# A change to a kernel

A Trainium2 kernel in Tile. Each change is traced through the code before it is run; then its result is given, and at the end why.

## The inputs

From the reference program:

~~~python
D_MODEL = 1024
BATCH = 1
SEQ = 512
DEPTH = 1
MEM_LEN = 256
POOL_WINDOWS = (2, 4, 8, 16)
POOL_GROUPS = 4
POOL_GROUP_DIM = D_MODEL // 8
POOL_DIM = POOL_GROUPS * POOL_GROUP_DIM
MLA_HEADS = 8
QK_NOPE_DIM = 128
QK_ROPE_DIM = 64
V_HEAD_DIM = 128
Q_LORA_RANK = 384
KV_LORA_RANK = 256
MLA_V_DIM = MLA_HEADS * V_HEAD_DIM
ROPE_THETA = 10000.0
Q_BLOCK = 128
XATTN_HEADS = 4
XATTN_HEAD_DIM = 128
XATTN_DIM = XATTN_HEADS * XATTN_HEAD_DIM
N_BRANCHES = 3
IN_SPLIT_SIZES = (POOL_DIM, Q_LORA_RANK, KV_LORA_RANK, QK_ROPE_DIM, XATTN_DIM, N_BRANCHES * D_MODEL)
D_IN = sum(IN_SPLIT_SIZES)
N_GROUPS = 4
EXPERTS_PER_GROUP = 8
N_EXPERTS = N_GROUPS * EXPERTS_PER_GROUP
TOP_K = 2
D_EXPERT = D_MODEL // 4
MOE_BLOCK = 128
RMS_EPS = 1e-6
NEG_INF = -1e30
kernel_name = "hybrid_pool_mla_memxattn_hmoe"
~~~

## The kernel

This version passes the check below. Parts that the changes do not touch are left out, as marked.

~~~python
from contextlib import ExitStack
import numpy as np
import concourse.bass as bass
import concourse.tile as tile
from concourse import mybir
from concourse._compat import with_exitstack
F32 = mybir.dt.float32
F32R = mybir.dt.float32r
BF16 = mybir.dt.bfloat16
I32 = mybir.dt.int32
AF = mybir.ActivationFunctionType
OP = mybir.AluOpType
AX = mybir.AxisListType.X
PSUM = bass.MemoryType.PSUM
DRAM = bass.MemoryType.DRAM
T = 512
D = 1024
MEM = 256
KD = 8
HEADS = 8
XHEADS = 4
WINDOWS = (2, 4, 8, 16)
NG = 4
EPG = 8
NE = 32
DE = 256
CAP = 64
EPS = 1e-6
# ... lines 29 to 36 stand in the diff
    nc = tc.nc
    v, s, g, pe = nc.vector, nc.scalar, nc.gpsimd, nc.tensor
    def pool(name, **kw):
        return tc.tile_pool(name=name, bufs=1, reuse_waits="tile", **kw)
    opened = []
    class Scope:
        def __init__(self, name, **kw):
            self.cm = pool(name, **kw)
            self.p = self.cm.__enter__()
            opened.append(self)
        def close(self):
            self.cm.__exit__(None, None, None)
            opened.remove(self)
    cst = Scope("cst").p
    U = Scope("u").p
    G2s = Scope("g2")
    G2 = G2s.p
    G1s = Scope("g1", side="right")
    G1 = G1s.p
    dram = Scope("dram", space=DRAM).p
    PAs = Scope("pa", space=PSUM)
    PA = PAs.p
    n = [0]
    def nm(b):
        n[0] += 1
        return f"{b}{n[0]}"
    def ut(dt=F32, shape=(128, 512)):
        return U.tile(list(shape), dt, tag="u", name=nm("u"), bufs=25)
    def gt(dt=F32, shape=(128, 512)):
        return G1.tile(list(shape), dt, tag="g", name=nm("g"), bufs=36)
    def mt(dt=F32, shape=(128, 512)):
        return G2.tile(list(shape), dt, tag="m", name=nm("m"), bufs=6)
    def rt(dt=F32, shape=(128, 1024)):
        return U.tile(list(shape), dt, tag="r", name=nm("r"), bufs=3)
# ... lines 71 to 167 stand in the diff
    c1 = 6.28125
    c2 = 2029.0 / 2 ** 20
# ... lines 170 to 177 stand in the diff
        v.scalar_tensor_tensor(t, m, -c1, ang, op0=OP.mult, op1=OP.add)
        v.scalar_tensor_tensor(t, m, -c2, t, op0=OP.mult, op1=OP.add)
        v.scalar_tensor_tensor(t, m, -c3, t, op0=OP.mult, op1=OP.add)
        if quarter:
            g.tensor_scalar(t, t, float(np.pi / 2), 0.0, op0=OP.add, op1=OP.add)
# ... lines 183 to 214 stand in the diff
        v.tensor_tensor(cur[:, :e], cur[:, :e], K[:, C_CNT + 16 * gi:C_CNT + 16 * gi + e], op=OP.mult)
# ... lines 216 to 483 stand in the diff
    L = R1[:, :, 0:36]
    for t in range(4):
        v.scalar_tensor_tensor(L[:, t], lgs[t][:, 0:36], r2[:, t:t + 1], brb, op0=OP.mult, op1=OP.add)
    sm = cst.tile([128, 16, 4], F32, name="sm")
    def bc(x, *shape):
        while len(x.shape) < len(shape):
            x = x.unsqueeze(len(x.shape))
# ... lines 491 to 494 left out
        v.tensor_reduce(mx, x, axis=AX, op=OP.max)
        v.tensor_tensor(tmp, x, bc(mx, 128, 4, w), op=OP.is_equal)
        v.scalar_tensor_tensor(tmp, tmp, -100.0, row(c, w), op0=OP.mult, op1=OP.add)
        v.tensor_reduce(ix, tmp, axis=AX, op=OP.min)
        v.tensor_tensor(dst, tmp, bc(ix, 128, 4, w), op=OP.is_equal)
# ... lines 500 to 510 left out
    A2 = R2[:, :, 96:128]
    t32 = R1[:, :, 64:96]
    first_max(A1, Le, t32, sm[:, 2], sm[:, 3], C_IO32, 32)
    v.scalar_tensor_tensor(Le, A1, NEG, Le, op0=OP.mult, op1=OP.add)
    first_max(A2, Le, t32, sm[:, 4], sm[:, 5], C_IO32, 32)
    Ab = ut(BF16, (128, 4, 32))
    v.tensor_tensor(Ab, A1, A2, op=OP.add)
# ... lines 518 to 525 stand in the diff
    v.tensor_tensor(t4, Lg, bc(sm[:, 0], 128, 4, 4), op=OP.subtract)
    s.activation(t4, t4, AF.Exp)
    v.tensor_reduce(sm[:, 6], t4, axis=AX, op=OP.add)
    v.tensor_tensor(sm[:, 7], sm[:, 4], sm[:, 2], op=OP.subtract)
    s.activation(sm[:, 8], sm[:, 7], AF.Exp)
    v.scalar_tensor_tensor(sm[:, 9], sm[:, 8], 1.0, sm[:, 6], op0=OP.add, op1=OP.mult)
    v.reciprocal(sm[:, 10], sm[:, 9])
# ... lines 533 to 542 left out
    v.scalar_tensor_tensor(Rw, A2, float(T), Rw, op0=OP.mult, op1=OP.add)
# ... lines 544 to 546 left out
        return x.rearrange("p t (a b) -> p t a b", b=2)
    v.tensor_copy(I6[:, :, :, :, 0], pairs(Rw))
    v.tensor_copy(I6[:, :, :, :, 1], pairs(Wd))
    v.tensor_tensor(I6[:, :, :, :, 2], pairs(Wd), I6[:, :, :, :, 1].bitcast(F32), op=OP.subtract)
    v.tensor_copy(INF[:, :, :, 6], bc(tok, 128, 4, 16))
    v.tensor_copy(INF[:, :, :, 7], bc(r2, 128, 4, 16))
    v.tensor_tensor(INF[:, :, :, 8], bc(r2, 128, 4, 16), INF[:, :, :, 7].bitcast(F32), op=OP.subtract)
# ... lines 554 to 563 stand in the diff
    toks = K[:, C_TOKS:C_TOKS + 128].unsqueeze(1).broadcast_to([128, 4, 128])
    def pair(cd, inf, wts, scatter):
        P = ut(F32R, (128, 4, 2, CAP))
        v.tensor_tensor(P, iota, cd.unsqueeze(3).broadcast_to([128, 4, 2, CAP]), op=OP.is_equal)
        P2 = P.rearrange("p t a b -> p t (a b)")
        ips = bank(PC, "inf", 1, (128, 10))
        for t in range(4):
# ... lines 571 to 594 left out
        gu = bank(PC, "gu", 1)
# ... lines 596 to 602 left out
        tp = bank(PC, "at", 1, (128, 2, 128))
# ... lines 604 to 622 left out
        yh, yl = rt(F32R), rt(F32R)
        for hf in range(2):
            hs = slice(hf * 512, (hf + 1) * 512)
# ... lines 626 to 629 left out
        PT = ut(F32R, (128, 4, 128))
        v.tensor_tensor(PT, toks, tk.unsqueeze(2).broadcast_to([128, 4, 128]), op=OP.is_equal)
        for t in range(4):
            for hf in range(2):
                hs = slice(hf * 512, (hf + 1) * 512)
                cb = bank(PC, "cb", 1)
                pe.matmul(cb, lhsT=PT[:, t], rhs=yh[:, hs], start=True, stop=False)
                pe.matmul(cb, lhsT=PT[:, t], rhs=yl[:, hs], start=False, stop=True)
                dst = ACC[:, t].rearrange("p a b -> p (a b)")[:, hs]
                v.tensor_tensor(dst, dst, cb, op=OP.add)
    NP = NE // 2
    for p in range(NP):
# ... lines 642 to 648 stand in the diff
                    yt = rt()
                    nc.sync.dma_start(yt, Y[b * T + t * 128:b * T + (t + 1) * 128])
                    dst = ACC[:, t].rearrange("p a b -> p (a b)")
                    g.tensor_tensor(dst, dst, yt, op=OP.add)
    with tc.If(nc.values_load(flag[0:1, 0:1], min_val=0, max_val=1) > 0):
        cdd = dram.tile([NP, 128, 4, 2], F32, name="cdd")
        ind = dram.tile([NP, 128, 4, 10], F32, name="ind")
# ... lines 656 to 658 left out
        with tc.For_i(0, NP, 1) as p:
# ... lines 660 to 666 left out
            for b in range(2):
                gu = W1.tile([128, KD, 2 * DE], F32, tag="gua", name=nm("gu"), bufs=3)
                wd = W1.tile([128, 2, D], F32, tag="wda", name=nm("wd"), bufs=3)
                src = a["w_e"].rearrange("(q two) p f -> q two p f", two=2)[bass.ds(p, 1), b].rearrange("a p f -> p (a f)")
# ... lines 671 to 682 left out
        s.activation(junk, x, AF.Square, accum_out=fs[:, 2 * t:2 * t + 1])
# ... lines 684 to 686 left out
    while opened:
        opened[-1].close()
def score_blocks(t, i):
    b = t[:, 128 * i:128 * i + 128]
    return bass.AP(tensor=b.tensor, offset=b.offset, ap=[list(b.ap[0]), [384, i + 1], [1, 128]])
def layout(i):
    f = lambda x: np.ascontiguousarray(x)
    c = np.zeros((128, C_END), np.float32)
# ... lines 695 to 702 stand in the diff
    c[:, C_IO4:C_IO4 + 4] = np.arange(4)
    c[:, C_IO32:C_IO32 + 32] = np.arange(32)
    c[:, C_TOKID:C_TOKID + 4] = ar[:, None] + 128 * np.arange(4)
    half = np.arange(0, 64, 2, dtype=np.float32) / np.float32(64)
    invf = np.float32(1.0) / (np.float32(10000.0) ** half).astype(np.float32)
    c[:, C_INVF] = np.tile(invf, 4)
    c[:, C_SGN] = np.tile(np.repeat(np.array([-1.0, 1.0]), 32), 2)
    for gi, w in enumerate(WINDOWS):
        c[:, C_CNT + 16 * gi:C_CNT + 16 * (gi + 1)] = np.float32(w) / np.minimum(np.arange(16) + 1, w).astype(np.float32)
    def cols(x, m):
        return x.reshape(m, 128).T
    p = np.concatenate([cols(i["mix_norm_g"], 8), cols(i["mem_norm_g"], 8), cols(i["q_norm_g"], 3), cols(i["kv_norm_g"], 2),
                        cols(i["pool_scale"], 4), cols(i["gate_b"], 24), cols(i["ffn_norm_g"], 8)], axis=1)
    def ktile(w):
        return w.reshape(-1, 128, w.shape[1]).transpose(1, 0, 2)
    def mtiles(w, m):
        k = w.shape[0] // 128
        return f(w.reshape(k, 128, m, 128).transpose(2, 1, 0, 3).reshape(m, 128, k * 128))
    w = i["w_in"][0]
# ... lines 722 to 728 stand in the diff
    gu = gu.transpose(0, 2, 1, 3).reshape(NE, 128, 4096)
# ... lines 730 to 735 stand in the diff
        "positions": f(i["positions"].reshape(1, T)),
        "w_in": mtiles(order, 38),
# ... lines 738 to 746 stand in the diff
        "w_r": f(np.concatenate([ktile(i["w_router_group"][0]), ktile(i["w_router_expert"][0])], axis=2)),
        "b_r": f(np.concatenate([i["b_router_group"][0], i["b_router_expert"][0]]).reshape(1, 36)),
        "w_e": f(np.concatenate([gu, wd], axis=2)),
        "final_g": f(i["final_norm_g"].reshape(1, D)),
    }
def kernel(**inputs):
    import concourse.bacc as bacc
# ... lines 754 to 762 left out
~~~

## The check

Each version is built for the chip and then run in the instruction-level simulator with its race detector on. The run must end, and the outputs must be finite and agree with the reference within bounds. A version can fail by a data race, a semaphore race, a deadlock, NaN or inf, wrong values, a read of memory that it has not written, or a refusal by the build. The simulator fills memory that was never written with NaN and refuses most reads of bytes that still belong to an earlier tile. Tile gives a tile its slot at its first write; tiles of one tag take their slots in the order in which the code first writes them, while other ready work may be reordered; a deadlock over slots is found when the kernel is built. The race detector takes semaphore waits and drains, with what follows from them, as order. Queue order serves between TensorE's matmuls and transposes, except in the row-tile case below; on another engine it does not order a compute instruction's write after an earlier compute instruction's read, whatever the distance. It also counts as data races, when nothing orders them, two engines on one PSUM bank and 32-partition quadrant, reads included; two matmuls from different row tiles of one tiling mode into one bank and quadrant; and two Pool instructions in which different Q7 cores both read or both write the same 16 partitions, the cores being counted from each operand's start partition. A wait on an engine's compute instruction covers its earlier compute instructions. Most reads of SBUF or PSUM bytes last written under another tensor's name are refused, padding included.

## Change 1, to the kernel above

~~~diff
--- before.py
+++ after.py
@@ -29,8 +29,9 @@
 BIG = 1024.0
 NEG = -1e30
 PE_PAIRS = 4
-C_IDENT, C_ONES, C_MASK, C_TRI, C_IOTA1, C_TOKS = 0, 128, 256, 384, 512, 640
-C_IO4, C_IO32, C_TOKID, C_TILE, C_INVF, C_SGN, C_CNT, C_END = 768, 772, 804, 808, 812, 813, 814, 878
+C_IDENT, C_ONES, C_IOTA1, C_TOKS, C_IO4, C_IO32 = 0, 128, 256, 384, 512, 516
+C_TOKID, C_TILE, C_INVF, C_SGN, C_CNT, C_END = 548, 552, 556, 557, 558, 622
+B_IDENT, B_ONES, B_MASK, B_TRI = 0, 128, 256, 384
 P_MIX, P_MEM, P_Q, P_KV, P_PS, P_GB, P_FFN, P_END = 0, 8, 16, 19, 21, 25, 49, 57
 @with_exitstack
 def trunk_and_moe(ctx, tc, a, out):
@@ -71,97 +72,179 @@
     def bank(p, tag, bufs, shape=(128, 512)):
         return p.tile(list(shape), F32, tag=tag, name=nm(tag), bufs=bufs)
     def mmb():
-        return bank(PA, "mm", 3)
+        return bank(PA, "mm", 4)
     K = cst.tile([128, C_END], F32, name="K")
-    nc.sync.dma_start(K, a["consts"])
     PR = cst.tile([128, P_END], F32, name="PR")
-    nc.sync.dma_start(PR, a["params"])
     KB = cst.tile([128, 512], BF16, name="KB")
     ident = K[:, C_IDENT:C_IDENT + 128]
     ones = K[:, C_ONES:C_ONES + 128]
     eps = cst.tile([128, 1], F32, name="eps")
-    g.memset(eps, EPS)
     wr = cst.tile([128, KD, 36], F32, name="wr")
     brb = cst.tile([128, 36], F32, name="brb")
+    sync = nc.sync
     def sub_lo(lo, x, hi, eng):
         eng.tensor_tensor(lo, x, hi.bitcast(F32), op=OP.subtract)
-    def split(hi, lo, x, eng=None):
-        s.copy(hi, x)
-        sub_lo(lo, x, hi, eng or v)
-    wcount = [0]
-    def wload(src, cols):
-        raw = rt()
-        nc.sync.dma_start(raw[:, :cols], src)
-        hi = G2.tile([128, 1024], F32R, tag="wh", name=nm("wh"), bufs=2)
-        lo = G2.tile([128, 1024], F32R, tag="wl", name=nm("wl"), bufs=2)
-        s.copy(hi[:, :cols], raw[:, :cols])
-        wcount[0] += 1
-        sub_lo(lo[:, :cols], raw[:, :cols], hi[:, :cols], g if wcount[0] % 2 else v)
-        return hi, lo
+    def split(hi, lo, x, eng=None, scale=None):
+        if scale is None:
+            s.copy(hi, x)
+            sub_lo(lo, x, hi, eng or v)
+        else:
+            s.activation(hi, x, AF.Copy, scale=scale)
+            v.scalar_tensor_tensor(lo, x, scale, hi.bitcast(F32), op0=OP.mult, op1=OP.subtract)
+    def rsqrt(dst, ms, inv):
+        s.activation(dst, ms, AF.Sqrt, bias=eps[:, 0:1], scale=inv)
+        v.reciprocal(dst, dst)
+    chunks = [("w_in", c, 1024) for c in range(6)]
+    chunks += [("pool_w", None, 512)] + [("w_in", c, 1024) for c in range(6, 10)]
+    chunks += [("w_mk", c, 1024) for c in range(4)] + [("w_mv", c, 1024) for c in range(4)]
+    chunks += [("w_in", c, 1024) for c in range(10, 14)]
+    chunks += [("w_in", 14 + b * 8 + d, 1024) for b in (1, 0, 2) for d in range(KD)]
+    chunks += [("w_bpm", d, 1024) for d in range(KD)]
+    chunks += [("w_r_", 0, 384), ("w_v", 0, 512), ("w_qk", 0, 640)]
+    for h in range(HEADS):
+        if h + 1 < HEADS:
+            chunks.append(("w_qk", h + 1, 640))
+        if h < 6:
+            chunks.append(("w_v", (h + 1) // 2, 512) if h % 2 else ("w_r_", h // 2 + 1, 384))
+    chunks += [("w_bl", d, 1024) for d in range(KD)] + [("w_o", d, 1024) for d in range(KD)]
+    LD = 3
+    class Stream:
+        raw, done, at = {}, {}, 0
+        nload = nsplit = 0
+        def load(self, upto):
+            while self.nload < min(upto, len(chunks)):
+                name, i, cols = chunks[self.nload]
+                r = rt()
+                sync.dma_start(r[:, :cols], a[name] if i is None else a[name][i])
+                self.raw[self.nload] = r
+                self.nload += 1
+        def split(self, upto):
+            while self.nsplit < min(upto, len(chunks)):
+                c = self.nsplit
+                cols = chunks[c][2]
+                r = self.raw.pop(c)
+                hi = G2.tile([128, 1024], F32R, tag="wh", name=nm("wh"), bufs=3)
+                lo = G2.tile([128, 1024], F32R, tag="wl", name=nm("wl"), bufs=3)
+                s.copy(hi[:, :cols], r[:, :cols])
+                sub_lo(lo[:, :cols], r[:, :cols], hi[:, :cols], v if c % 3 == 0 else g)
+                self.done[c] = (hi, lo)
+                self.nsplit += 1
+        def use(self, name, i, ahead=1):
+            c = self.at
+            assert chunks[c][:2] == (name, i), (chunks[c], name, i)
+            self.at += 1
+            self.split(c + 1 + ahead)
+            self.load(self.nsplit + LD)
+            return self.done.pop(c)
+    WS = Stream()
     def mm3(ps, terms, start=True, stop=True):
         m = len(terms)
         for i, (lh, ll, rh, rl) in enumerate(terms):
             pe.matmul(ps, lhsT=lh, rhs=rh, start=start and i == 0, stop=False)
             pe.matmul(ps, lhsT=lh, rhs=rl, start=False, stop=False)
+        for i, (lh, ll, rh, rl) in enumerate(terms):
             pe.matmul(ps, lhsT=ll, rhs=rh, start=False, stop=stop and i == m - 1)
-    def rsqrt(dst, ms, inv):
-        s.activation(dst, ms, AF.Sqrt, bias=eps[:, 0:1], scale=inv)
-        v.reciprocal(dst, dst)
-    xh, xl, sqs = [], [], []
-    acc = None
+    def kterms(w, rhs, n=KD, base=0):
+        return [(w[0][:, (base + k) * 128:(base + k + 1) * 128], w[1][:, (base + k) * 128:(base + k + 1) * 128], rhs[k][0], rhs[k][1])
+                for k in range(n)]
+    late = []
+    def defer(n, f):
+        late.append([n, f])
+    def tick():
+        for e in late:
+            e[0] -= 1
+        for e in [e for e in late if e[0] <= 0]:
+            late.remove(e)
+            e[1]()
+    order = tc.manual_schedule()
+    order.__enter__()
+    sync.dma_start(PR, a["params"])
+    g.memset(eps, EPS)
+    xs, acc, acc2 = [], None, None
+    sqs = []
     for k in range(KD):
         xr = mt()
-        nc.sync.dma_start(xr, a["xT"][:, k])
+        sync.dma_start(xr, a["xT"][:, k])
+        if k == 0:
+            WS.load(1)
+        if k == 4:
+            WS.load(2)
         h, l = ut(F32R), ut(F32R)
         gk = PR[:, P_MIX + k:P_MIX + k + 1]
-        s.activation(h, xr, AF.Copy, scale=gk)
-        v.scalar_tensor_tensor(l, xr, gk, h.bitcast(F32), op0=OP.mult, op1=OP.subtract)
+        split(h, l, xr, scale=gk)
+        if k == 0:
+            WS.split(1)
+        xs.append((h, l))
         sq = gt()
-        s.activation(sq, xr, AF.Square)
-        if acc is None:
-            acc = sq
+        if k % 2:
+            s.activation(sq, xr, AF.Square)
+            if acc is None:
+                acc = sq
+            else:
+                v.tensor_tensor(acc, acc, sq, op=OP.add)
         else:
-            v.tensor_tensor(acc, acc, sq, op=OP.add)
-        xh.append(h)
-        xl.append(l)
-    ps = bank(PA, "st", 1)
-    pe.matmul(ps, lhsT=ones, rhs=acc, start=True, stop=True)
+            g.tensor_tensor(sq, xr, xr, op=OP.mult)
+            if acc2 is None:
+                acc2 = sq
+            else:
+                sqs.append(sq)
+    sync.dma_start(K, a["consts"])
+    for sq in sqs:
+        v.tensor_tensor(acc2, acc2, sq, op=OP.add)
+    v.tensor_tensor(acc, acc, acc2, op=OP.add)
     rx = gt()
-    rsqrt(rx, ps, 1.0 / D)
-    s.copy(KB[:, 0:512], K[:, 0:512])
-    nc.sync.dma_start(wr, a["w_r"])
-    nc.sync.dma_start(brb, a["b_r"].broadcast_to([128, 36]))
+    def unit(name, i, rhs):
+        w = WS.use(name, i)
+        ps = mmb()
+        mm3(ps, kterms(w, rhs))
+        tick()
+        return ps
     def inproj(c):
-        hi, lo = wload(a["w_in"][c], 1024)
-        ps = mmb()
-        mm3(ps, [(hi[:, k * 128:(k + 1) * 128], lo[:, k * 128:(k + 1) * 128], xh[k], xl[k]) for k in range(KD)])
-        return ps
-    def scaled(c, alloc):
-        ps = inproj(c)
+        return unit("w_in", c, xs)
+    def scaled(ps, alloc, eng=None):
         z = alloc()
         v.tensor_tensor(z, ps, rx, op=OP.mult)
         return z
-    def latent(cs, gcol):
-        zs = [scaled(c, gt) for c in cs]
-        st = bank(PA, "st", 1)
-        for i, z in enumerate(zs):
-            sq = mt()
-            s.activation(sq, z, AF.Square)
-            pe.matmul(st, lhsT=ones, rhs=sq, start=i == 0, stop=i == len(zs) - 1)
+    def latent_start(pss):
+        zs = [scaled(ps, gt) for ps in pss]
+        sq = []
+        for z in zs:
+            q = mt()
+            s.activation(q, z, AF.Square)
+            sq.append(q)
+        return zs, sq
+    def latent_end(st, gcol, res):
+        zs, sq = st
+        ps = mmb()
+        for i, q in enumerate(sq):
+            pe.matmul(ps, lhsT=ones, rhs=q, start=i == 0, stop=i == len(sq) - 1)
         r = mt()
-        rsqrt(r, st, 1.0 / (128 * len(zs)))
-        res = []
+        rsqrt(r, ps, 1.0 / (128 * len(zs)))
         for i, z in enumerate(zs):
             v.scalar_tensor_tensor(z, z, PR[:, gcol + i:gcol + i + 1], r, op0=OP.mult, op1=OP.mult)
             h, l = gt(F32R), gt(F32R)
             split(h, l, z, g)
             res.append((h, l))
-        return res
-    ckv = latent((0, 1), P_KV)
-    cq = latent((2, 3, 4), P_Q)
+    p0 = inproj(0)
+    p1 = inproj(1)
+    ps = mmb()
+    pe.matmul(ps, lhsT=ones, rhs=acc, start=True, stop=True)
+    rsqrt(rx, ps, 1.0 / D)
+    kb = mt()
+    sync.dma_start(kb, a["consts_b"])
+    s.copy(KB, kb)
+    sync.dma_start(wr, a["w_r"])
+    sync.dma_start(brb, a["b_r"].broadcast_to([128, 36]))
+    ckv, cq = [], []
+    p2 = inproj(2)
+    lkv = latent_start((p0, p1))
+    p3 = inproj(3)
+    p4 = inproj(4)
+    latent_end(lkv, P_KV, ckv)
+    lq = latent_start((p2, p3, p4))
     pos = mt(I32)
-    nc.sync.dma_start(pos, a["positions"].broadcast_to([128, T]))
-    ang = mt()
+    sync.dma_start(pos, a["positions"].broadcast_to([128, T]))
+    ang = gt()
     v.tensor_copy(ang, pos)
     v.tensor_scalar(ang, ang, K[:, C_INVF:C_INVF + 1], None, op0=OP.mult)
     TWO_PI = 2.0 * np.pi
@@ -170,8 +253,9 @@
     c3 = float(TWO_PI - c1 - c2)
     MAGIC = 12582912.0
     PI_LO = 3.1415925
+    sgn = K[:, C_SGN:C_SGN + 1]
     tabs = []
-    for quarter in (1, 0):
+    def table(quarter):
         t, m = gt(), mt()
         g.tensor_scalar(m, ang, 1.0 / TWO_PI, 0.25 * quarter, op0=OP.mult, op1=OP.add)
         g.tensor_scalar(m, m, MAGIC, -MAGIC, op0=OP.add, op1=OP.add)
@@ -183,32 +267,49 @@
         g.tensor_scalar(t, t, PI_LO, -PI_LO, op0=OP.min, op1=OP.max)
         s.activation(t, t, AF.Sin)
         tabs.append(t)
+    table(1)
+    table(0)
     cos, sin = tabs
-    sgn = K[:, C_SGN:C_SGN + 1]
     v.tensor_scalar(sin, sin, sgn, None, op0=OP.mult)
-    def rope(x, src):
-        b = mt()
+    def rope_a(src):
+        x, b = mt(), mt()
         for q in range(4):
             o = (q ^ 1) * 32
             s.copy(b[q * 32:(q + 1) * 32], src[o:o + 32])
         v.tensor_tensor(x, src, cos, op=OP.mult)
         g.tensor_tensor(b, b, sin, op=OP.mult)
         g.tensor_tensor(x, x, b, op=OP.add)
-    kr = scaled(5, mt)
-    krr = mt()
-    rope(krr, kr)
+        return x
+    p5 = inproj(5)
+    latent_end(lq, P_Q, cq)
+    kr = scaled(p5, mt)
     K2, kl = gt(F32R), gt(F32R)
-    split(K2, kl, krr)
-    pw = wload(a["pool_w"], 512)
-    yp = []
+    split(K2, kl, rope_a(kr))
+    ms = []
+    macc = [None]
+    def mem_prep(k2):
+        mr = mt(F32, (128, 2, MEM))
+        sync.dma_start(mr, a["memT"][:, 2 * k2:2 * k2 + 2])
+        h, l = ut(F32R, (128, 2, MEM)), ut(F32R, (128, 2, MEM))
+        for j in range(2):
+            split(h[:, j], l[:, j], mr[:, j], scale=PR[:, P_MEM + 2 * k2 + j:P_MEM + 2 * k2 + j + 1])
+            ms.append((h[:, j], l[:, j]))
+        sq = mt()
+        s.activation(sq, mr.rearrange("p a b -> p (a b)"), AF.Square)
+        if macc[0] is None:
+            macc[0] = sq
+        else:
+            g.tensor_tensor(macc[0], macc[0], sq, op=OP.add)
+    yp = [None] * 4
+    pw = WS.use("pool_w", None)
     for gi, w in enumerate(WINDOWS):
-        u = scaled(6 + gi, mt)
+        u = scaled(inproj(6 + gi), mt)
         cur = u
         d = 1
         while d < w:
             nx = mt()
-            g.tensor_tensor(nx[:, d:], cur[:, d:], cur[:, :T - d], op=OP.add)
-            v.tensor_copy(nx[:, :d], cur[:, :d])
+            v.tensor_tensor(nx[:, d:], cur[:, d:], cur[:, :T - d], op=OP.add)
+            g.tensor_copy(nx[:, :d], cur[:, :d])
             cur = nx
             d *= 2
         e = w - 1
@@ -216,268 +317,412 @@
         v.scalar_tensor_tensor(cur, cur, 1.0 / w, u, op0=OP.mult, op1=OP.subtract)
         h, l = mt(F32R), mt(F32R)
         split(h, l, cur, g)
-        ps = mmb()
-        sl = slice(gi * 128, (gi + 1) * 128)
-        mm3(ps, [(pw[0][:, sl], pw[1][:, sl], h, l)])
-        sc = PR[:, P_PS + gi:P_PS + gi + 1]
-        h, l = gt(F32R), gt(F32R)
-        s.activation(h, ps, AF.Copy, scale=sc)
-        v.scalar_tensor_tensor(l, ps, sc, h.bitcast(F32), op0=OP.mult, op1=OP.subtract)
-        yp.append((h, l))
-    mh, ml = [], []
-    acc = None
-    for k2 in range(4):
-        mr = mt(F32, (128, 2, MEM))
-        nc.sync.dma_start(mr, a["memT"][:, 2 * k2:2 * k2 + 2])
-        h, l = gt(F32R, (128, 2, MEM)), gt(F32R, (128, 2, MEM))
+        def mix(gi=gi, h=h, l=l):
+            ps = mmb()
+            sl = slice(gi * 128, (gi + 1) * 128)
+            mm3(ps, [(pw[0][:, sl], pw[1][:, sl], h, l)])
+            yh, yl = gt(F32R), gt(F32R)
+            split(yh, yl, ps, scale=PR[:, P_PS + gi:P_PS + gi + 1])
+            yp[gi] = (yh, yl)
+        defer(1, mix)
+        mem_prep(gi)
+    g.tensor_tensor(macc[0][:, :MEM], macc[0][:, :MEM], macc[0][:, MEM:], op=OP.add)
+    rm = gt()
+    rmp = cst.tile([128, 2], F32, name="rmp")
+    def mem_norm():
+        st = mmb()
+        pe.matmul(st[:, :MEM], lhsT=ones, rhs=macc[0][:, :MEM], start=True, stop=True)
+        rsqrt(rm[:, :MEM], st[:, :MEM], 1.0 / D)
+        st = mmb()
         for j in range(2):
-            gk = PR[:, P_MEM + 2 * k2 + j:P_MEM + 2 * k2 + j + 1]
-            s.activation(h[:, j], mr[:, j], AF.Copy, scale=gk)
-            v.scalar_tensor_tensor(l[:, j], mr[:, j], gk, h[:, j].bitcast(F32), op0=OP.mult, op1=OP.subtract)
-            mh.append(h[:, j])
-            ml.append(l[:, j])
-        sq = mt()
-        s.activation(sq, mr.rearrange("p a b -> p (a b)"), AF.Square)
-        if acc is None:
-            acc = sq
-        else:
-            g.tensor_tensor(acc, acc, sq, op=OP.add)
-    g.tensor_tensor(acc[:, :MEM], acc[:, :MEM], acc[:, MEM:], op=OP.add)
-    st = bank(PA, "st", 1)
-    pe.matmul(st[:, :MEM], lhsT=ones, rhs=acc[:, :MEM], start=True, stop=True)
-    rm = gt()
-    rsqrt(rm[:, :MEM], st[:, :MEM], 1.0 / D)
-    rmp = cst.tile([128, 2], F32, name="rmp")
-    st = bank(PA, "st", 1)
-    for j in range(2):
-        pe.matmul(st[:, j:j + 1], lhsT=acc[:, j * 128:(j + 1) * 128], rhs=ones[:, 0:1], start=True, stop=True)
-    rsqrt(rmp, st[:, 0:2], 1.0 / D)
+            pe.matmul(st[:, j:j + 1], lhsT=macc[0][:, j * 128:(j + 1) * 128], rhs=ones[:, 0:1], start=True, stop=True)
+        rsqrt(rmp, st[:, 0:2], 1.0 / D)
     km = []
     for h_ in range(XHEADS):
-        hi, lo = wload(a["w_mk"][h_], 1024)
+        w = WS.use("w_mk", h_)
         ps = mmb()
-        mm3(ps[:, :MEM], [(hi[:, k * 128:(k + 1) * 128], lo[:, k * 128:(k + 1) * 128], mh[k], ml[k]) for k in range(KD)])
+        mm3(ps[:, :MEM], kterms(w, ms))
+        if h_ == 0:
+            tick()
+            mem_norm()
         t = mt()
         v.tensor_tensor(t[:, :MEM], ps[:, :MEM], rm[:, :MEM], op=OP.mult)
         kk = gt(F32R)
-        s.copy(kk[:, :MEM], t[:, :MEM])
-        sub_lo(kk[:, MEM:], t[:, :MEM], kk[:, :MEM], v)
+        split(kk[:, :MEM], kk[:, MEM:], t[:, :MEM])
         km.append(kk)
     vps = [mmb(), mmb()]
     for c in range(4):
-        hi, lo = wload(a["w_mv"][c], 1024)
+        w = WS.use("w_mv", c)
         for j in range(2):
             js = slice(j * 128, (j + 1) * 128)
-            mm3(vps[j], [(mh[2 * c + i][:, js], ml[2 * c + i][:, js], hi[:, i * 512:(i + 1) * 512], lo[:, i * 512:(i + 1) * 512])
+            mm3(vps[j], [(ms[2 * c + i][0][:, js], ms[2 * c + i][1][:, js], w[0][:, i * 512:(i + 1) * 512], w[1][:, i * 512:(i + 1) * 512])
                          for i in range(2)], start=c == 0, stop=c == 3)
     vm = []
     for j in range(2):
         h, l = gt(F32R), gt(F32R)
-        s.activation(h, vps[j], AF.Copy, scale=rmp[:, j:j + 1])
-        v.scalar_tensor_tensor(l, vps[j], rmp[:, j:j + 1], h.bitcast(F32), op0=OP.mult, op1=OP.subtract)
+        split(h, l, vps[j], scale=rmp[:, j:j + 1])
         vm.append((h, l))
-    def softmax(S, w, scale):
+    xq = []
+    for h_ in range(XHEADS):
+        z = scaled(inproj(10 + h_), mt)
+        h, l = ut(F32R), ut(F32R)
+        split(h, l, z, scale=128.0 ** -0.5)
+        xq.append((h, l))
+    def softmax(S, w):
         st4 = cst.tile([128, 4], F32, tag="st4", name=nm("st4"), bufs=6)
-        v.reduce_max(st4[:, 0:1], S[:, :w], axis=AX)
-        v.tensor_scalar(st4[:, 1:2], st4[:, 0:1], -scale, None, op0=OP.mult)
+        v.reduce_max(st4[:, 0:1], S[:, :w], axis=AX, negate=True)
         P = mt()
-        s.activation(P[:, :w], S[:, :w], AF.Exp, bias=st4[:, 1:2], scale=scale, accum_out=st4[:, 2:3])
-        v.reciprocal(st4[:, 3:4], st4[:, 2:3])
-        g.tensor_scalar(P[:, :w], P[:, :w], st4[:, 3:4], 1.0, op0=OP.mult, op1=OP.mult)
-        return P
+        s.activation(P[:, :w], S[:, :w], AF.Exp, bias=st4[:, 0:1], accum_out=st4[:, 1:2])
+        def finish():
+            v.reciprocal(st4[:, 2:3], st4[:, 1:2])
+            g.tensor_scalar(P[:, :w], P[:, :w], st4[:, 2:3], 1.0, op0=OP.mult, op1=OP.mult)
+        return P, finish
     def ptile():
-        return G2.tile([128, 1664], F32R, tag="pt", name=nm("pt"), bufs=3)
+        return G2.tile([128, 1664], F32R, tag="pt", name=nm("pt"), bufs=2)
+    G1big = cst.tile([128, KD, T], F32, tag="acc", name="g1big", bufs=1)
+    gates = [[None] * KD for _ in range(3)]
+    gext = []
+    def gate_alloc(b, d):
+        if b == 1:
+            return G1big[:, d]
+        if b == 0 or d == 0:
+            return ut()
+        if d <= 5:
+            return gt()
+        if not gext:
+            gext.append(ptile())
+        return gext[0][:, (d - 6) * 512:(d - 5) * 512].bitcast(F32)
+    sig = []
+    def gate_units():
+        for b in (1, 0, 2):
+            for d in range(KD):
+                w = WS.use("w_in", 14 + b * 8 + d)
+                ps = mmb()
+                tm = kterms(w, xs)
+                for k, (lh, ll, rh, rl) in enumerate(tm):
+                    pe.matmul(ps, lhsT=lh, rhs=rh, start=k == 0, stop=False)
+                    pe.matmul(ps, lhsT=lh, rhs=rl, start=False, stop=False)
+                    if k == 5:
+                        yield
+                for k, (lh, ll, rh, rl) in enumerate(tm):
+                    pe.matmul(ps, lhsT=ll, rhs=rh, start=False, stop=k == KD - 1)
+                t = gate_alloc(b, d)
+                v.tensor_tensor(t, ps, rx, op=OP.mult)
+                gates[b][d] = t
+                c = P_GB + b * 8 + d
+                f = (lambda t=t, c=c: s.activation(t, t, AF.Sigmoid, bias=PR[:, c:c + 1]))
+                if sig is not None and mem_busy[0]:
+                    sig.append(f)
+                else:
+                    f()
+                yield
+    mem_busy = [True]
+    GU = gate_units()
+    def fill():
+        next(GU, None)
+        tick()
+    zero = rt()
+    g.memset(zero, 0.0)
+    Y = dram.tile([2 * T, D], F32, name="Y")
+    for i in range(8):
+        sync.dma_start(Y[i * 128:(i + 1) * 128], zero)
     ym = []
     for h_ in range(XHEADS):
-        z = scaled(10 + h_, mt)
-        qh, ql = gt(F32R), gt(F32R)
-        split(qh, ql, z, g)
+        qh, ql = xq[h_]
         ph, pl = ptile(), ptile()
+        Ps = []
         for i in range(4):
             S = bank(PA, "s", 2)
             qs = slice(i * 128, (i + 1) * 128)
             mm3(S[:, :MEM], [(qh[:, qs], ql[:, qs], km[h_][:, :MEM], km[h_][:, MEM:])])
-            P = softmax(S, MEM, 128.0 ** -0.5)
+            P, fin = softmax(S, MEM)
+            Ps.append(P)
+            defer(1, fin)
+            if i % 2:
+                fill()
+        for i in range(4):
+            qs = slice(i * 128, (i + 1) * 128)
             tp = bank(PA, "tp", 2, (128, 4, 128))
             for j in range(2):
-                pe.transpose(tp[:, j], P[:, j * 128:(j + 1) * 128], ident)
+                pe.transpose(tp[:, j], Ps[i][:, j * 128:(j + 1) * 128], ident)
             dh = ph[:, :1024].rearrange("p (j q) -> p j q", j=2)[:, :, qs]
             dl = pl[:, :1024].rearrange("p (j q) -> p j q", j=2)[:, :, qs]
-            s.copy(dh, tp[:, 0:2])
-            sub_lo(dl, tp[:, 0:2], dh, v)
+            split(dh, dl, tp[:, 0:2])
+            if i % 2:
+                fill()
         ps = mmb()
         hs = slice(h_ * 128, (h_ + 1) * 128)
         mm3(ps, [(vm[j][0][:, hs], vm[j][1][:, hs], ph[:, j * T:(j + 1) * T], pl[:, j * T:(j + 1) * T]) for j in range(2)])
         h, l = gt(F32R), gt(F32R)
         split(h, l, ps)
         ym.append((h, l))
-    zero = rt()
-    g.memset(zero, 0.0)
-    Y = dram.tile([2 * T, D], F32, name="Y")
-    for i in range(8):
-        nc.sync.dma_start(Y[i * 128:(i + 1) * 128], zero)
-    G1big = cst.tile([128, KD, T], F32, tag="acc", name="g1big", bufs=1)
-    gates = [[None] * KD for _ in range(3)]
-    for b in (0, 2, 1):
-        for d in range(KD):
-            if b == 1:
-                t = G1big[:, d]
-            elif b == 2 and d >= 1:
-                t = gt()
-            else:
-                t = ut()
-            ps = inproj(14 + b * 8 + d)
-            v.tensor_tensor(t, ps, rx, op=OP.mult)
-            c = P_GB + b * 8 + d
-            s.activation(t, t, AF.Sigmoid, bias=PR[:, c:c + 1])
-            gates[b][d] = t
-    part = []
+        fill()
+    mem_busy[0] = False
+    for f in sig:
+        f()
+    for _ in GU:
+        tick()
+    part = gates[0]
     for d in range(KD):
-        hi, lo = wload(a["w_bpm"][d], 1024)
+        w = WS.use("w_bpm", d)
         res = []
         for j, y in enumerate((yp, ym)):
             ps = mmb()
-            mm3(ps, [(hi[:, (4 * j + k) * 128:(4 * j + k + 1) * 128], lo[:, (4 * j + k) * 128:(4 * j + k + 1) * 128], y[k][0], y[k][1])
-                     for k in range(4)])
+            mm3(ps, kterms(w, y, 4, 4 * j))
             res.append(ps)
-        p = ut()
-        v.tensor_tensor(p, res[0], gates[0][d], op=OP.mult)
-        t = mt()
-        v.tensor_tensor(t, res[1], gates[2][d], op=OP.mult)
-        g.tensor_tensor(p, p, t, op=OP.add)
-        part.append(p)
+        v.tensor_tensor(part[d], res[0], part[d], op=OP.mult)
+        v.tensor_tensor(gates[2][d], res[1], gates[2][d], op=OP.mult)
+        g.tensor_tensor(part[d], part[d], gates[2][d], op=OP.add)
+        gates[2][d] = None
     scale = 192.0 ** -0.5
-    yb = []
-    for hp in range(HEADS // 2):
-        wq = wload(a["w_uqn"][hp], 768)
-        wq2 = wload(a["w_uqr"][hp], 384)
-        wkv = wload(a["w_ukv"][hp], 1024)
+    Q2, V, QK, PT, yb = {}, {}, {}, {}, [None] * HEADS
+    def proj_r(p):
+        w = WS.use("w_r_", p)
         ps = mmb()
-        mm3(ps, [(wq2[0][:, k * 128:(k + 1) * 128], wq2[1][:, k * 128:(k + 1) * 128], cq[k][0], cq[k][1]) for k in range(3)])
-        x = mt()
-        rope(x, ps)
-        Q2 = [ut(F32R), ut(F32R)]
-        s.copy(Q2[0][0:64], x[0:64])
-        s.copy(Q2[1][64:128], x[64:128])
-        v.tensor_tensor(Q2[0][64:128], x[0:64], Q2[0][0:64].bitcast(F32), op=OP.subtract)
-        v.tensor_tensor(Q2[1][0:64], x[64:128], Q2[1][64:128].bitcast(F32), op=OP.subtract)
-        vh, vl = [], []
-        for t2 in range(2):
-            ps = mmb().rearrange("p (a b) -> p a b", a=2)
-            for i in range(2):
-                ts_ = slice((2 * t2 + i) * 128, (2 * t2 + i + 1) * 128)
-                mm3(ps[:, i], [(ckv[k][0][:, ts_], ckv[k][1][:, ts_],
-                                wkv[0][:, 512 + k * 256:512 + (k + 1) * 256], wkv[1][:, 512 + k * 256:512 + (k + 1) * 256])
-                               for k in range(2)])
-            h, l = ut(F32R, (128, 2, 256)), ut(F32R, (128, 2, 256))
-            split(h, l, ps)
-            vh += [h[:, 0], h[:, 1]]
-            vl += [l[:, 0], l[:, 1]]
-        for hh in range(2):
-            ps = mmb()
-            mm3(ps, [(wq[0][:, (hh * 3 + k) * 128:(hh * 3 + k + 1) * 128], wq[1][:, (hh * 3 + k) * 128:(hh * 3 + k + 1) * 128],
-                      cq[k][0], cq[k][1]) for k in range(3)])
-            qh, ql = gt(F32R), gt(F32R)
-            split(qh, ql, ps)
-            ps = mmb()
-            mm3(ps, [(wkv[0][:, (hh * 2 + k) * 128:(hh * 2 + k + 1) * 128], wkv[1][:, (hh * 2 + k) * 128:(hh * 2 + k + 1) * 128],
-                      ckv[k][0], ckv[k][1]) for k in range(2)])
-            kh, kl_ = gt(F32R), gt(F32R)
-            split(kh, kl_, ps)
-            ph, pl = ptile(), ptile()
-            rb = slice(hh * 64, hh * 64 + 64)
-            for i in range(4):
-                w = (i + 1) * 128
-                qs = slice(i * 128, (i + 1) * 128)
-                S = bank(PA, "s", 2)
-                mm3(S[:, :w], [(qh[:, qs], ql[:, qs], kh[:, :w], kl_[:, :w])], stop=False)
-                pe.matmul(S[:, :w], lhsT=Q2[hh][:, qs], rhs=K2[:, :w], start=False, stop=False)
-                pe.matmul(S[:, :w], lhsT=Q2[hh][rb, qs], rhs=kl[rb, :w], start=False, stop=False)
-                pe.matmul(S[:, i * 128:w], lhsT=KB[:, 0:128], rhs=KB[:, C_MASK:C_MASK + 128], start=False, stop=True)
-                P = softmax(S, w, scale)
-                tp = bank(PA, "tp", 2, (128, 4, 128))
-                for j in range(i + 1):
-                    pe.transpose(tp[:, j], P[:, j * 128:(j + 1) * 128], ident)
-                dh = score_blocks(ph, i)
-                s.copy(dh, tp[:, :i + 1])
-                sub_lo(score_blocks(pl, i), tp[:, :i + 1], dh, v)
-            ps = mmb()
-            hs = slice(hh * 128, (hh + 1) * 128)
-            for j in range(4):
-                o = 512 * j
-                wd_ = T - j * 128
-                mm3(ps[:, j * 128:], [(vh[j][:, hs], vl[j][:, hs], ph[:, o:o + wd_], pl[:, o:o + wd_])], start=j == 0, stop=j == 3)
-            h, l = gt(F32R), gt(F32R)
-            split(h, l, ps)
-            yb.append((h, l))
+        mm3(ps, kterms(w, cq, 3))
+        x, b = mt(), mt()
+        for q in range(4):
+            o = (q ^ 1) * 32
+            s.copy(b[q * 32:(q + 1) * 32], ps[o:o + 32])
+        v.tensor_tensor(x, ps, cos, op=OP.mult)
+        g.tensor_tensor(b, b, sin, op=OP.mult)
+        g.tensor_tensor(x, x, b, op=OP.add)
+        Q2[p] = [gt(F32R), gt(F32R)]
+        def rest():
+            A, B = Q2[p]
+            s.activation(A[0:64], x[0:64], AF.Copy, scale=scale)
+            s.activation(B[64:128], x[64:128], AF.Copy, scale=scale)
+            v.scalar_tensor_tensor(A[64:128], x[0:64], scale, A[0:64].bitcast(F32), op0=OP.mult, op1=OP.subtract)
+            v.scalar_tensor_tensor(B[0:64], x[64:128], scale, B[64:128].bitcast(F32), op0=OP.mult, op1=OP.subtract)
+        defer(3, rest)
+    def proj_v(p, half, w):
+        if half == 0:
+            V[p] = []
+        ps = mmb().rearrange("p (a b) -> p a b", a=2)
+        for i in range(2):
+            ts_ = slice((2 * half + i) * 128, (2 * half + i + 1) * 128)
+            mm3(ps[:, i], [(ckv[k][0][:, ts_], ckv[k][1][:, ts_], w[0][:, k * 256:(k + 1) * 256], w[1][:, k * 256:(k + 1) * 256])
+                           for k in range(2)])
+        h, l = ut(F32R, (128, 2, 256)), ut(F32R, (128, 2, 256))
+        split(h, l, ps)
+        V[p] += [(h[:, 0], l[:, 0]), (h[:, 1], l[:, 1])]
+    def proj_q(h_):
+        w = WS.use("w_qk", h_)
+        ps = mmb()
+        mm3(ps, kterms(w, cq, 3))
+        qh, ql = ut(F32R), ut(F32R)
+        split(qh, ql, ps, scale=scale)
+        QK[h_] = [qh, ql, w]
+    def proj_k(h_):
+        w = QK[h_].pop()
+        ps = mmb()
+        mm3(ps, kterms(w, ckv, 2, 3))
+        kh, kl_ = ut(F32R), ut(F32R)
+        split(kh, kl_, ps)
+        QK[h_] += [kh, kl_]
+    def scores(h_, i):
+        qh, ql, kh, kl_ = QK[h_]
+        A = Q2[h_ // 2][h_ % 2]
+        rb = slice((h_ % 2) * 64, (h_ % 2) * 64 + 64)
+        w = (i + 1) * 128
+        qs = slice(i * 128, w)
+        S = bank(PA, "s", 2)
+        mm3(S[:, :w], [(qh[:, qs], ql[:, qs], kh[:, :w], kl_[:, :w])], stop=False)
+        pe.matmul(S[:, :w], lhsT=A[:, qs], rhs=K2[:, :w], start=False, stop=False)
+        pe.matmul(S[:, :w], lhsT=A[rb, qs], rhs=kl[rb, :w], start=False, stop=False)
+        pe.matmul(S[:, i * 128:w], lhsT=KB[:, 0:128], rhs=KB[:, B_MASK:B_MASK + 128], start=False, stop=True)
+        P, fin = softmax(S, w)
+        PT[h_, i] = P
+        defer(1, fin)
+    def trans(h_, i):
+        P = PT.pop((h_, i))
+        if i == 3:
+            PT[h_] = (ptile(), ptile())
+        ph, pl = PT[h_]
+        tp = bank(PA, "tp", 2, (128, 4, 128))
+        for j in range(i + 1):
+            pe.transpose(tp[:, j], P[:, j * 128:(j + 1) * 128], ident)
+        split(score_blocks(ph, i), score_blocks(pl, i), tp[:, :i + 1])
+    def mix_v(h_):
+        ph, pl = PT.pop(h_)
+        vv = V[h_ // 2]
+        ps = mmb()
+        hs = slice((h_ % 2) * 128, (h_ % 2) * 128 + 128)
+        for j in range(4):
+            o, wd_ = 512 * j, T - j * 128
+            mm3(ps[:, j * 128:], [(vv[j][0][:, hs], vv[j][1][:, hs], ph[:, o:o + wd_], pl[:, o:o + wd_])], start=j == 0, stop=j == 3)
+        h, l = gt(F32R), gt(F32R)
+        split(h, l, ps)
+        yb[h_] = (h, l)
+    proj_r(0)
+    tick()
+    w = WS.use("w_v", 0)
+    proj_v(0, 0, w)
+    tick()
+    proj_v(0, 1, w)
+    tick()
+    proj_q(0)
+    tick()
+    proj_k(0)
+    tick()
+    bl = {}
+    def lat(d, ks, stop=False):
+        if d not in bl:
+            bl[d] = (WS.use("w_bl", d), mmb())
+        w, ps = bl[d]
+        tm = [(w[0][:, k * 128:(k + 1) * 128], w[1][:, k * 128:(k + 1) * 128], yb[k][0], yb[k][1]) for k in ks]
+        mm3(ps, tm, start=ks[0] == 0, stop=stop)
+    for h_ in range(HEADS):
+        last = h_ == HEADS - 1
+        scores(h_, 3)
+        tick()
+        if h_:
+            trans(h_ - 1, 0)
+        if last:
+            lat(0, [0, 1, 2, 3])
+        else:
+            proj_q(h_ + 1)
+        tick()
+        if h_:
+            mix_v(h_ - 1)
+            tick()
+        scores(h_, 2)
+        tick()
+        if last:
+            lat(0, [4, 5])
+        else:
+            proj_k(h_ + 1)
+        tick()
+        trans(h_, 3)
+        scores(h_, 1)
+        tick()
+        if last:
+            lat(0, [6])
+            lat(1, [0, 1])
+        elif h_ < 6:
+            p = h_ // 2 + 1
+            if h_ % 2:
+                w = WS.use("w_v", p)
+                proj_v(p, 0, w)
+            else:
+                proj_r(p)
+        tick()
+        trans(h_, 2)
+        scores(h_, 0)
+        tick()
+        if last:
+            lat(1, [2, 3, 4])
+        elif h_ < 6 and h_ % 2:
+            proj_v(p, 1, w)
+        tick()
+        trans(h_, 1)
+    tick()
+    lat(1, [5, 6])
+    trans(7, 0)
+    lat(2, [0, 1, 2])
+    mix_v(7)
+    lat(2, [3, 4, 5, 6])
     merged = []
-    ex = [ptile(), ptile()]
-    for d in range(KD):
-        hi, lo = wload(a["w_bl"][d], 1024)
-        ps = mmb()
-        mm3(ps, [(hi[:, k * 128:(k + 1) * 128], lo[:, k * 128:(k + 1) * 128], yb[k][0], yb[k][1]) for k in range(KD)])
+    mx = []
+    def merge(d):
+        ps = bl[d][1]
         t = mt()
         v.tensor_tensor(t, ps, G1big[:, d], op=OP.mult)
         g.tensor_tensor(t, t, part[d], op=OP.add)
         if d < 4:
             h, l = ut(F32R), ut(F32R)
         elif d == 4:
-            h, l = mt(F32R), mt(F32R)
+            h, l = ut(F32R), mt(F32R)
         else:
-            h, l = (e[:, (d - 5) * 512:(d - 4) * 512] for e in ex)
+            if not mx:
+                mx.extend([ptile(), ptile()])
+            h, l = (e[:, (d - 5) * 512:(d - 4) * 512] for e in mx)
         split(h, l, t)
         merged.append((h, l))
+    for d in range(3):
+        lat(d, [7], stop=True)
+        merge(d)
+    for d in range(3, KD):
+        lat(d, list(range(KD)), stop=True)
+        merge(d)
     G1s.close()
-    PAs.close()
-    PBs = Scope("pb", space=PSUM)
-    PB = PBs.p
     W1 = Scope("w1", side="right").p
+    W = {}
     def load_expert(e):
         p, q, b = (W1, "a", 3) if e % 5 < 3 else (W2, "b", 2)
         gu = p.tile([128, KD, 2 * DE], F32, tag="gu" + q, name=nm("gu"), bufs=b)
         wd = p.tile([128, 2, D], F32, tag="wd" + q, name=nm("wd"), bufs=b)
-        nc.sync.dma_start(gu, a["w_e"][e, :, 0:4096].rearrange("p (k f) -> p k f", k=KD))
-        nc.sync.dma_start(wd, a["w_e"][e, :, 4096:6144].rearrange("p (k f) -> p k f", k=2))
-        return gu, wd
-    ACC = cst.tile([128, 4, KD, 128], F32, tag="acc", name="ACC", bufs=1)
-    lgs = [bank(PB, "lg", 4, (128, 64)) for _ in range(4)]
+        sync.dma_start(gu, a["w_e"][e, :, 0:4096].rearrange("p (k f) -> p k f", k=KD))
+        sync.dma_start(wd, a["w_e"][e, :, 4096:6144].rearrange("p (k f) -> p k f", k=2))
+        W[e] = (gu, wd)
     X2 = []
     ssum = None
-    for d in range(KD):
-        hi, lo = wload(a["w_o"][d], 1024)
-        xr = mt()
-        nc.sync.dma_start(xr, a["xT"][:, d])
-        ps = bank(PB, "mm", 2)
-        mm3(ps, [(hi[:, k * 128:(k + 1) * 128], lo[:, k * 128:(k + 1) * 128], merged[k][0], merged[k][1]) for k in range(KD)])
-        v.tensor_tensor(xr, ps, xr, op=OP.add)
-        xg = mt()
-        s.activation(xg, xr, AF.Copy, scale=PR[:, P_FFN + d:P_FFN + d + 1])
-        sq = mt()
-        s.activation(sq, xr, AF.Square)
-        if ssum is None:
-            ssum = sq
+    def o_unit(d, ks):
+        if d not in bl:
+            bl[d] = (WS.use("w_o", d), (mmb() if d < 2 else bank(PB, "mm", 2)))
+        w, ps = bl[d]
+        tm = kterms(w, merged)
+        if ks == 0:
+            for k in range(5):
+                pe.matmul(ps, lhsT=tm[k][0], rhs=tm[k][2], start=k == 0, stop=False)
+                pe.matmul(ps, lhsT=tm[k][0], rhs=tm[k][3], start=False, stop=False)
         else:
-            g.tensor_tensor(ssum, ssum, sq, op=OP.add)
+            for k in range(5, KD):
+                pe.matmul(ps, lhsT=tm[k][0], rhs=tm[k][2], start=False, stop=False)
+                pe.matmul(ps, lhsT=tm[k][0], rhs=tm[k][3], start=False, stop=False)
+            for k in range(KD):
+                pe.matmul(ps, lhsT=tm[k][1], rhs=tm[k][2], start=False, stop=k == KD - 1)
+    def o_post(d, xr, xg):
         for t in range(4):
             pe.matmul(lgs[t][:, 0:36], lhsT=xg[:, t * 128:(t + 1) * 128], rhs=wr[:, d], start=d == 0, stop=d == KD - 1)
-        tp = bank(PB, "tr", 2, (128, 4, 128))
-        for t in range(4):
-            pe.transpose(tp[:, t], xr[:, t * 128:(t + 1) * 128], ident)
-        s.copy(ACC[:, :, d], tp)
         tp = bank(PB, "tr", 2, (128, 4, 128))
         for t in range(4):
             pe.transpose(tp[:, t], xg[:, t * 128:(t + 1) * 128], ident)
         h, l = ut(F32R, (128, 4, 128)), ut(F32R, (128, 4, 128))
         split(h, l, tp)
         X2.append((h, l))
-    W = {}
-    st = bank(PB, "mm", 2)
+        tp = bank(PB, "tr", 2, (128, 4, 128))
+        for t in range(4):
+            pe.transpose(tp[:, t], xr[:, t * 128:(t + 1) * 128], ident)
+        s.copy(ACC[:, :, d], tp)
+    bl.clear()
+    ACC = cst.tile([128, 4, KD, 128], F32, tag="acc", name="ACC", bufs=1)
+    PAs.close()
+    PBs = Scope("pb", space=PSUM)
+    PB = PBs.p
+    mmb = lambda: bank(PB, "mm", 2)
+    lgs = [bank(PB, "lg", 4, (128, 64)) for _ in range(4)]
+    pend = None
+    for d in range(KD):
+        xr = mt()
+        sync.dma_start(xr, a["xT"][:, d])
+        o_unit(d, 0)
+        if pend:
+            o_post(*pend)
+        o_unit(d, 1)
+        v.tensor_tensor(xr, bl[d][1], xr, op=OP.add)
+        xg = mt()
+        s.activation(xg, xr, AF.Copy, scale=PR[:, P_FFN + d:P_FFN + d + 1])
+        sq = mt()
+        if d == KD - 1:
+            s.activation(sq, xr, AF.Square)
+        else:
+            g.tensor_tensor(sq, xr, xr, op=OP.mult)
+        if ssum is None:
+            ssum = sq
+        else:
+            (v if d == KD - 1 else g).tensor_tensor(ssum, ssum, sq, op=OP.add)
+        pend = (d, xr, xg)
+        if 1 <= d <= 3:
+            load_expert(d - 1)
+    o_post(*pend)
+    st = mmb()
     for t in range(4):
         pe.matmul(st[:, t:t + 1], lhsT=ssum[:, t * 128:(t + 1) * 128], rhs=ones[:, 0:1], start=True, stop=True)
     G2s.close()
     W2 = Scope("w2").p
-    for e in range(5):
-        W[e] = load_expert(e)
+    load_expert(3)
+    load_expert(4)
     r2 = cst.tile([128, 4], F32, name="r2")
     rsqrt(r2, st[:, 0:4], 1.0 / D)
     R1 = ut(F32, (128, 4, 128))
@@ -518,8 +763,8 @@
     cps = bank(PB, "mm", 2, (128, 4, 32))
     for t in range(4):
         for j in range(t):
-            pe.matmul(cps[:, t], lhsT=KB[:, C_ONES:C_ONES + 128], rhs=Ab[:, j], start=j == 0, stop=False)
-        pe.matmul(cps[:, t], lhsT=KB[:, C_TRI:C_TRI + 128], rhs=Ab[:, t], start=t == 0, stop=True)
+            pe.matmul(cps[:, t], lhsT=KB[:, B_ONES:B_ONES + 128], rhs=Ab[:, j], start=j == 0, stop=False)
+        pe.matmul(cps[:, t], lhsT=KB[:, B_TRI:B_TRI + 128], rhs=Ab[:, t], start=t == 0, stop=True)
     code = cst.tile([128, 4, NE], F32, name="code")
     v.scalar_tensor_tensor(code, cps, 1.0, Ab, op0=OP.add, op1=OP.mult)
     t4 = R1[:, :, 36:40]
@@ -554,10 +799,11 @@
     v.tensor_copy(INF[:, :, :, 9], bc(tok, 128, 4, 16))
     mps = bank(PB, "mm", 2, (128, 32))
     for t in range(4):
-        pe.matmul(mps, lhsT=KB[:, C_ONES:C_ONES + 128], rhs=Ab[:, t], start=t == 0, stop=t == 3)
+        pe.matmul(mps, lhsT=KB[:, B_ONES:B_ONES + 128], rhs=Ab[:, t], start=t == 0, stop=t == 3)
     v.reduce_max(sm[:, 13, 0:1], mps, axis=AX)
     flag = cst.tile([128, 1], I32, name="flag")
     v.tensor_scalar(flag, sm[:, 13, 0:1], float(CAP), None, op0=OP.is_gt)
+    order.__exit__(None, None, None)
     PBs.close()
     PC = Scope("pc", space=PSUM).p
     iota = K[:, C_IOTA1:C_IOTA1 + 128].rearrange("p (a b) -> p a b", a=2).unsqueeze(1).broadcast_to([128, 4, 2, CAP])
@@ -642,7 +888,7 @@
         pair(code[:, :, 2 * p:2 * p + 2], INF[:, :, p], [W.pop(2 * p), W.pop(2 * p + 1)], p < NP - PE_PAIRS)
         for e in (2 * p + 5, 2 * p + 6):
             if e < NE:
-                W[e] = load_expert(e)
+                load_expert(e)
         if p == NP - PE_PAIRS:
             for t in range(4):
                 for b in range(2):
@@ -695,8 +941,8 @@
     ar = np.arange(128)
     c[:, C_IDENT:C_IDENT + 128] = np.eye(128)
     c[:, C_ONES:C_ONES + 128] = 1.0
-    c[:, C_MASK:C_MASK + 128] = np.where(ar[None, :] > ar[:, None], NEG, 0.0)
-    c[:, C_TRI:C_TRI + 128] = ar[:, None] < ar[None, :]
+    b = np.concatenate([np.eye(128), np.ones((128, 128)), np.where(ar[None, :] > ar[:, None], NEG, 0.0),
+                        ar[:, None] < ar[None, :]], axis=1).astype(np.float32)
     c[:, C_IOTA1:C_IOTA1 + 128] = np.tile(np.arange(1, CAP + 1), 2)
     c[:, C_TOKS:C_TOKS + 128] = np.arange(128)
     c[:, C_TILE:C_TILE + 4] = 128 * np.arange(4)
@@ -722,7 +968,8 @@
     rope = w[:, 1152:1216]
     order = np.concatenate([w[:, 896:1152], w[:, 512:896], rope, rope, w[:, 0:512], w[:, 1216:]], axis=1)
     wq = i["w_uq"][0].reshape(3, 128, 4, 2, 192)
-    wuk = i["w_uk"][0].reshape(2, 128, 4, 2, 128).transpose(2, 1, 3, 0, 4).reshape(4, 128, 512)
+    wqn = wq[..., :128].transpose(2, 3, 1, 0, 4).reshape(HEADS, 128, 384)
+    wuk = i["w_uk"][0].reshape(2, 128, HEADS, 128).transpose(2, 1, 0, 3).reshape(HEADS, 128, 256)
     wuv = i["w_uv"][0].reshape(2, 128, 4, 256).transpose(2, 1, 0, 3).reshape(4, 128, 512)
     wmk = i["w_mem_kv"][0]
     gu = np.concatenate([i["w_gate_e"][0].reshape(NE, KD, 128, DE), i["w_up_e"][0].reshape(NE, KD, 128, DE)], axis=3)
@@ -730,6 +977,7 @@
     wd = i["w_down_e"][0].reshape(NE, 2, 128, D).transpose(0, 2, 1, 3).reshape(NE, 128, 2048)
     return {
         "consts": c,
+        "consts_b": f(b),
         "params": f(p),
         "xT": f(i["x"][0].T.reshape(KD, 128, T).transpose(1, 0, 2)),
         "memT": f(i["mem"][0].T.reshape(KD, 128, MEM).transpose(1, 0, 2)),
@@ -738,9 +986,9 @@
         "pool_w": f(i["pool_w"][0].transpose(1, 0, 2).reshape(128, 512)),
         "w_mk": mtiles(wmk[:, :512], 4),
         "w_mv": f(wmk[:, 512:].reshape(4, 2, 128, 512).transpose(0, 2, 1, 3).reshape(4, 128, 1024)),
-        "w_uqn": f(wq[..., :128].transpose(2, 1, 3, 0, 4).reshape(4, 128, 768)),
-        "w_uqr": f(wq[..., 128:].transpose(2, 1, 0, 3, 4).reshape(4, 128, 384)),
-        "w_ukv": f(np.concatenate([wuk, wuv], axis=2)),
+        "w_qk": f(np.concatenate([wqn, wuk], axis=2)),
+        "w_r_": f(wq[..., 128:].transpose(2, 1, 0, 3, 4).reshape(4, 128, 384)),
+        "w_v": f(wuv),
         "w_bpm": f(np.concatenate([mtiles(i["w_br_pool"][0], 8), mtiles(i["w_br_mem"][0], 8)], axis=2)),
         "w_bl": mtiles(i["w_br_mla"][0], 8),
         "w_o": mtiles(i["w_out"][0], 8),
~~~

### Trace

1. Hunks in order.
- Constants: K shrinks from 878 to 622 columns; the mask and triangle move to `consts_b`, read through `B_*`.
- `mmb` goes from 3 to 4 banks and tag "st" goes. `wload` becomes `Stream`, with "wh"/"wl" 2→3 and "r" still 3. `defer`/`tick` appear, and `order = tc.manual_schedule()` is entered.
- Norms and latents are restructured. The rotary table becomes a function. The pool mix is deferred.
- Memory keys and values: ms moves to "u", `rm` stays in "g". "pt" goes 3→2. Gates become a generator.
- MLA becomes pipelined closures: `scores`, `trans`, `mix_v`, `lat`, `merge`.
- Output projection: `o_unit`/`o_post`, pool PB. `load_expert` now stores into W.
- Routing uses `B_ONES`/`B_TRI`, and `order.__exit__` follows the flag.
- The layout adds `consts_b`, `w_qk`, `w_r_`, `w_v`.

2. Constants. The new offsets are 0,128,256,384,512,516,548,552,556,557,558,622; 558+64=622 agrees. KB is written by `s.copy(KB, kb)` from a 512-column tile before `scores` reads `KB[:, B_MASK:...]`. `ones` is first read at `pe.matmul(ps, lhsT=ones, rhs=acc...)`, after `sync.dma_start(K, ...)`. Closed.

3. Weight layouts. `w_qk` is 384+256=640 columns; `proj_k` uses base 3, n 2, hence columns 384 to 640. `w_r_` is 384 and `w_v` is 512. All agree with `chunks`.

4. PSUM. PA holds mm 4, s 2, tp 2: 8 banks of 2 KiB. PB holds lg 4, mm 2, tr 2: 8. In the last MLA stretch `lat` holds three "mm" banks (d=0,1,2) and `mix_v(7)` takes the fourth. It fits.

5. Tag "u", 25 slots. xs takes 16, ms 8 (24). xq takes 8 after ms is read out by the `w_mv` loop. Gates b=0 and `gates[2][0]` take 9: 16+9=25. In MLA: part 8, two V pairs 8, two heads of q/k 8, giving 24. Later X2 takes 16 beside 9 merged: 25. It fits.

6. Tag "g", 36 slots. Lasting tiles are rx 1, ckv 4, cq 6, cos/sin 2, K2/kl 2: 15. Adding yp 8, ym 8 and vm 4 gives 35 at the last memory head. After vm, five gate tiles give 15+16+5=36. In MLA, 14+16+4=34. It fits.

7. Tag "m", 6 slots. Window loop: macc, u, cur, nx, then h, l: at most 6. Output loop at `xr`: merged l, ssum, previous xr and xg, new xr: 5, and `o_post` frees two before xg and sq. It fits. Tag "pt": gext is reached only after the memory heads, since 4×5 `fill` calls cover 10 gate units, short of b=2. `mix_v(h_-1)` precedes `trans(h_, 3)`. It fits.

8. Does `zero = rt()` find an "r" slot? Chunk numbers: w_in 0–5, pool_w 6, w_in 7–10, w_mk 11–14, w_mv 15–18, w_in 19–22, gates from 23. After use of 22, nsplit=24 and nload=27, so raws 24, 25, 26 hold all three slots. The memset waits for raw 24, which is split at use of 23 by `s.copy` and, as 24%3==0, by VectorE. Neither sits behind the Pool memset on its own queue, and between there and the first `fill` the scores need no Pool result. The sync queue then runs the Y stores before raw 27. No cross-engine cycle follows from per-engine order; a strictly serial slot allocator could still object, which the printed lines do not settle.

9. Does "wh", with 3 slots, cover the weights held by `lat`? `use` runs `self.split(c + 1 + ahead)` with ahead=1, so using chunk c also splits c+1.
- `lat(0, [0, 1, 2, 3])` uses w_bl 0 and splits w_bl 1. w_qk 7 is still wanted by nothing after `proj_k(7)`.
- `lat(1, [0, 1])` uses w_bl 1 and splits w_bl 2. Now slots hold w_bl 0, 1, 2.
- `lat(2, [0, 1, 2])` uses w_bl 2 and splits w_bl 3: `s.copy(hi[:, :cols], r[:, :cols])` into a fourth "wh" tile.

10. Are any of the three free by then? `bl[d]` keeps each weight, and the last reads are `lat(d, [7], stop=True)` in `for d in range(3)`. Those read columns 896 to 1024 of w_bl 0, 1 and 2 with `yb[7]`. All three stand after `mix_v(7)`. So the copy into w_bl 3 must wait for `lat(0, [7])`, the earliest release.

11. What does `lat(0, [7])` wait for? It multiplies by `yb[7]`, written in `mix_v(7)` by `split(h, l, ps)`, whose first instruction is `s.copy(hi, x)` on ScalarE. In the code, that copy follows the w_bl 3 copy, because `lat(2, [0, 1, 2])` stands before `mix_v(7)`. The Trainium skill's PSUM page states that the ScalarE queue is strict FIFO, so a waiting instruction at its head holds the later one.

12. Could the later copy be moved ahead? This region lies between `order.__enter__()` and `order.__exit__(None, None, None)` of `tc.manual_schedule()`, so the code order is the schedule order. The cycle is: ScalarE copy of w_bl 3 → slot of w_bl 0 → PE `lat(0, [7])` → `yb[7]` → ScalarE copy in `mix_v(7)`, behind the first. The "wl" tile repeats it with its 3 slots. A free reordering could break it.

13. Remaining places. W1 opens after `G1s.close()`, on the right side. ACC reuses "acc" after G1big's last read in `merge`; its first write in `o_post` is later. Q2's `rest` runs on the third tick, before `scores(0, 3)`. No further fault is met.

14. Weighing. The slot cycle of steps 9 to 12 does not depend on timing, and slot deadlocks are found at build, ahead of any run. The zero tile of step 8 would be the same class. The forecast is a deadlock over the weight slots at the look-ahead split of w_bl 3.

Verdict before the run: it deadlocks (chance of passing: 10 in 100).

### Result

The version deadlocked.

~~~text
DeadlockException: Deadlock detected!
Tile r794_3823 (needed by I-3824, InstDMACopy from kernel.py::118) is waiting for a slot of tag 'r' of pool 'u' (bufs=3); all of that tag's slots are held by r738_3563, r768_3687, r784_3767.
Tile wh792_3819 (needed by I-3821, InstTensorCopy from kernel.py::128) is waiting for a slot of tag 'wh' of pool 'g2' (bufs=3); all of that tag's slots are held by wh736_3559, wh766_3683, wh782_3763.
If the tiles on a line above must be live at the same time, raise bufs= for their tag or give some of them another tag.
  line 1007, in kernel: with tile.TileContext(nc) as tc:
~~~

## Trying a fix

Steps 9 to 12 found this. `wh792_3819` is the split of w_bl 3; `wh736_3559`, `wh766_3683` and `wh782_3763` hold w_bl 0 to 2. The "r" line follows: w_bl 3 to 5 fill its slots. Opening `lat(2)` must not split ahead.

~~~diff
--- before.py
+++ after.py
@@ -569,5 +569,5 @@
     def lat(d, ks, stop=False):
         if d not in bl:
-            bl[d] = (WS.use("w_bl", d), mmb())
+            bl[d] = (WS.use("w_bl", d, ahead=0 if d == 2 else 1), mmb())
         w, ps = bl[d]
         tm = [(w[0][:, k * 128:(k + 1) * 128], w[1][:, k * 128:(k + 1) * 128], yb[k][0], yb[k][1]) for k in ks]
~~~

Opening w_bl 2 now splits and loads nothing. `lat(3)` splits w_bl 3 and 4 after `mix_v(7)` and all three closing reads, so two "wh" and two "wl" slots come free; w_bl 6 and 7 then take the two freed "r" slots. No tile is added. The risk is a later fault that this deadlock hid, in the output stage or at run time; the printed counts speak for a pass. Chance of passing: 72 in 100.

The patched version passed the check.

The run confirms the cure under the check, though the patched version was not run on a chip. "Must not split ahead" is too strong: opening `lat(2)` after `mix_v(7)` would also put the w_bl 3 split behind the copy that it needs. Three slots each of "wh" and "wl" come free, of which two are taken at once. Given up is the early split of w_bl 3; no other place shows the slip.

## Why change 1 failed

A look-ahead split may wait for a slot only if the release of at least one tile that holds a slot of the tag does not depend on an instruction that the waiting split holds back, such as a later one on its engine. Here the cycle comes from the three slots of "wh", the ScalarE order and `tc.manual_schedule()`, which keeps each engine's instructions in the order of the code.

Before the change, each `w_bl` weight was loaded and multiplied in full within one turn of its loop, after every head's output was written. No partial product kept a weight slot waiting for `mix_v(7)`.

On a chip. The build stops while the instructions are being ordered, so no program exists and nothing reaches a chip.

The trace in hindsight. The forecast was right, by the right cause; steps 9 to 12 decided it. Step 12 is wrong that "wl" repeats the cycle. The split of w_bl 3 is chunk 74, and 74 % 3 is 2, so its subtraction runs on Pool, and nothing that `lat(0, [7])` waits for stands behind it there; the message lists only "r" and "wh". The doubt left open in step 8, about `zero = rt()`, is settled: the patched version builds and passes with that line untouched, although the split that frees its slot stands later in the code. The code order of step 12 therefore binds each engine's own instructions, not all engines together.

To carry over. When weights are split ahead into a tag with few slots and their products are left partly accumulated, count the tiles live at each look-ahead split. Check that the release of at least one of them does not depend on an instruction that the waiting split holds back, such as a later one on its engine, above all under a manual schedule. A release by another engine that is written later is safe if nothing it needs is held back.
